# A change to a kernel

A Trainium2 kernel in raw Bass. Each change is traced through the code before it is run; then its result is given, and at the end why.

## The inputs

From the reference program:

~~~python
D_MODEL = 1024
BATCH = 1
SEQ = 256
DEPTH = 2
GRID_W = 64
ROPE_THETA = 10000.0
Q_BLOCK = 128
EPS = 1e-6
PLE_DIM = 256
MLA_HEADS = 8
MLA_Q_LORA = 256
MLA_KV_LORA = 128
MLA_NOPE = 64
MLA_ROPE = 32
MLA_V = 64
GLA_HEADS = 4
GLA_DK = 64
GLA_DV = 128
GLA_GATE_RANK = 16
GLA_GATE_NORM = 16.0
GLA_CHUNK = 64
GQA_HEADS = 16
GQA_KV_HEADS = 4
GQA_HEAD_DIM = 64
N_EXPERTS = 16
EC_CAPACITY_FACTOR = 2
EXPERT_FF = 1024
D_MIX = MLA_HEADS * MLA_V + GLA_HEADS * GLA_DV
EVEN_SPLITS = (MLA_Q_LORA, MLA_KV_LORA, MLA_ROPE,
               GLA_HEADS * GLA_DK, GLA_HEADS * GLA_DK, GLA_HEADS * GLA_DV,
               2 * GLA_GATE_RANK, GLA_HEADS * GLA_DV)
ODD_SPLITS = (GQA_HEADS * GQA_HEAD_DIM, GQA_KV_HEADS * GQA_HEAD_DIM, GQA_KV_HEADS * GQA_HEAD_DIM)
N_EVEN = (DEPTH + 1) // 2
N_ODD = DEPTH // 2
DEEPNORM_ALPHA = (2.0 * DEPTH) ** 0.25
DEEPNORM_BETA = (8.0 * DEPTH) ** -0.25
HEAD_DIM = 64
RET_HEADS = (3 * D_MODEL // 8) // HEAD_DIM
RET_CHUNK = 256
MOBA_TOPK = 3
def setup_inputs(seed=0):
    out = dict(first_inputs(seed))
    for name, value in second_inputs(seed + 1).items():
        if name != "x":
            out[name + "_2"] = value
    return out
def setup_inputs(seed=0):
    import zlib
    import numpy as np
    out = dict(_drawn_inputs(seed))
    spreads = {}
    factors = {'mla_q_norm': 8.0,
     'mla_kv_norm': 8.0,
     'gla_gate_w_fwd': 3.378,
     'gla_gate_b_fwd': 6.922,
     'gla_gate_w_bwd': 3.218,
     'gla_gate_b_bwd': 6.989,
     'gla_norm': 8.0,
     'gqa_q_norm': 8.0,
     'gqa_k_norm': 8.0,
     'ple_gate_b': 8.0,
     'ffn1_norm_2': 3.975,
     'conv_b_2': 2.946,
     'conv_ln_g_2': 28.35,
     'conv_ln_b_2': 26.001,
     'ffn2_norm_2': 5.069,
     'final_norm_2': 7.46,
     'mix_norm_2': 3.729}
    for name, (base, spread) in spreads.items():
        noise = np.random.default_rng([zlib.crc32(name.encode()), seed]).standard_normal(out[name].shape)
        drawn = base * np.exp(spread * noise) if base else spread * noise
        out[name] = __import__('jax').numpy.asarray(drawn.astype(out[name].dtype))
    for name, factor in factors.items():
        out[name] = (out[name] * factor).astype(out[name].dtype)
    return out
~~~

## The kernel

This version passes the check below. Parts that the changes do not touch are left out, as marked.

~~~python
import concourse.bass as bass
import concourse.mybir as mybir
import numpy as np
from concourse.alu_op_type import AluOpType as ALU
F32 = mybir.dt.float32
BF16 = mybir.dt.bfloat16
I32 = mybir.dt.int32
F32R = mybir.dt.float32r
ACT = mybir.ActivationFunctionType
AX = mybir.AxisListType.X
P = 128
SEQ = 256
TILES = SEQ // P
D = 1024
DC = D // P
# ... lines 16 to 40 left out
EXPERTS, FF, PLE_DIM = 16, 1024, 256
# ... lines 42 to 44 left out
FIRST, ASIDE, SPARE_PART = 2, 5, 3
# ... lines 46 to 54 left out
MIX_UNITS = [(4 * RW + 3 * MW, 2 * CONV_W), (0, RW), (RW, RW), (2 * RW, RW), (4 * RW, MW), (4 * RW + MW, MW),
# ... lines 56 to 67 left out
    same = (m // CHUNK) == (l // CHUNK)
# ... lines 69 to 104 left out
class WeightStream:
    def __init__(self, nc, ring):
        self.ring = ring
        self.arrived = [nc.alloc_semaphore(f"weights_arrived_{s}") for s in range(WEIGHT_SLOTS)]
        self.used = nc.alloc_semaphore("weights_used")
        self.units, self.value = [], []
        self.total = [0] * WEIGHT_SLOTS
        self.issued = self.taken = 0
        self.aside = []
    def add(self, loads, index, n_loads=1):
        slot = len(self.units) % WEIGHT_SLOTS
        self.total[slot] += 16 * n_loads
        self.units.append((loads, index))
        self.value.append(self.total[slot])
# ... lines 119 to 121 left out
    def slot(self, u):
        return self.ring[:, u % WEIGHT_SLOTS, :]
    def load(self, sp, u, index):
        for dst, src in self.units[u][0](self.slot(u), index):
            sp.dma_start(dst, src).then_inc(self.arrived[u % WEIGHT_SLOTS], 16)
    def issue(self, sp, upto=None):
        for u in range(self.issued, min(self.taken + WEIGHT_SLOTS, len(self.units)) if upto is None else upto):
            if u >= WEIGHT_SLOTS:
                sp.wait_ge(self.used, u - WEIGHT_SLOTS + 1)
            self.load(sp, u, self.units[u][1])
            self.issued = u + 1
    def wait(self, pe, u):
        pe.wait_ge(self.arrived[u % WEIGHT_SLOTS], self.value[u])
def columns_of(w, n0, width):
    return w[:, n0:n0 + width].rearrange("(c p) n -> p c n", p=P)
def plan_weights(nc, stream, t):
    def matrix(w, n, leading=0, units=None):
# ... lines 139 to 141 left out
        for n0, width in units:
# ... lines 143 to 146 left out
            stream.add(loads, n0)
    def up_projections(slot, _):
        uq = slot[:, 0:2 * MLA_HEADS * MLA_QK].rearrange("p (c n) -> p c n", c=2)
        ukv = slot[:, 2 * MLA_HEADS * MLA_QK:2 * MLA_HEADS * MLA_QK + D]
        return [(uq, t["w_uq"][0].rearrange("(c p) n -> p c n", p=P)), (ukv, t["w_ukv"][0])]
    def ple_projection(slot, layer):
        return [(slot[:, 0:2 * D].rearrange("p (c n) -> p c n", c=2),
                 t["ple_w"][layer].rearrange("(c p) n -> p c n", p=P))]
    def experts(layer):
        def up_half(name, which):
            def loads(slot, e):
                w = t[name][layer, bass.ds(e, 1)].rearrange("e (p h c) f -> p (e h) (c f)", p=P, h=2)
                return [(slot, w[:, which, :])]
            return loads
        def down_half(which):
            def loads(slot, e):
                w = t["w2"][layer, bass.ds(e, 1)].rearrange("e (k p r) n -> p (e k) (r n)", p=P, r=4)
                return [(slot, w[:, which, :])]
            return loads
        def gate_half(slot, n0):
# ... lines 167 to 174 stand in the diff
    def ffn(which, layer):
        wg, wu, wd = (t[f"ffn{which}_{k}_2"] for k in ("wg", "wu", "wd"))
        def up(slot, f0):
            halves = slot.rearrange("p (h c f) -> p h c f", h=2, c=DC)
            return [(halves[:, h], w[layer, :, bass.ds(f0, FG)].rearrange("(c p) f -> p c f", p=P))
                    for h, w in enumerate((wg, wu))]
        def down(slot, f0):
            return [(slot[:, 0:2 * D].rearrange("p (c n) -> p c n", c=2),
                     wd[layer, bass.ds(f0, FG), :].rearrange("(c p) n -> p c n", p=P))]
        for i in range(F_GROUPS):
            stream.add(up, i * FG, 2)
            stream.add(down, i * FG)
    for layer in range(DEPTH):
        if layer % 2 == 0:
            matrix(t["w_in_even"][0], EVEN_IN, units=EVEN_UNITS)
            stream.add(up_projections, 0, 2)
            for _ in range(EVEN_BLANKS):
                stream.add(lambda slot, _: [], 0, 0)
# ... lines 193 to 199 stand in the diff
        matrix(t["w_in_2"][layer], IN_2, units=MIX_UNITS)
        for _ in range(MIX_BLANKS):
            stream.add(lambda slot, _: [], 0, 0)
        matrix(t["w_out_2"][layer], D)
        ffn(2, layer)
def build_program(nc, t, out):
    address = {}
    def sb(name, *dims, dtype=F32):
        made = nc.alloc_sbuf_tensor(name, [P, *dims], dtype)
        address[name] = nc.sbuf_base - int(np.prod(dims)) * (2 if dtype == BF16 else 4)
        return made
    ring = sb("weight_ring", WEIGHT_SLOTS, SLOT)
    spare_unit = sb("spare_unit", SLOT)
    x = sb("x", TILES, D)
# ... lines 214 to 216 left out
    ln_params = sb("ln_params", 2, D)
# ... lines 218 to 228 left out
    stat = sb("stat", 128)
# ... lines 230 to 243 left out
    assert PLE_IN_AT + TILES * PLE_DIM + 2 * SEQ == REST_AT + TILES * D
    in_chunks = lambda tile: tile.rearrange("p (q c) -> p q c", c=DC)
    even_quarters = over("even_quarters", "x_cols", 0, 2, D)
    gate_quarters = ((even_quarters[:, 0, :], even_quarters[:, 1, :]),
                     (over("quarter_hi", "arena", ONE_HOT_AT, D)[:, :], over("quarter_lo", "arena", RANKS_AT, D)[:, :]))
# ... lines 249 to 252 left out
    down_hi, down_lo = over("down_hi", "arena", 8192, 2, D), over("down_lo", "arena", 10240, 2, D)
# ... lines 254 to 263 left out
    stream = WeightStream(nc, ring)
# ... lines 265 to 306 left out
        for layer in range(DEPTH):
# ... lines 308 to 395 left out
    def columns_ready(engine, c=DC - 1):
# ... lines 397 to 399 left out
    def to_columns(block, src, high, low, first_high, load, first_low=None, rows_ready=None, cast_first=False,
# ... lines 401 to 406 left out
        def _(sp):
            load(sp)
# ... lines 409 to 424 left out
    class PartedProducts:
        def __init__(self, first, n, x_high, x_low, banks, parts=w_parts, freed=None,
                     x_made=None, tile_done=None, columns=None, after=None, halves_first=False):
            self.first, self.n, self.x_high, self.x_low, self.banks, self.freed = first, n, x_high, x_low, banks, freed
            self.w_hi, self.w_lo = parts
# ... lines 430 to 445 left out
        def part_high(self, act, i, half):
            k = self.order.index((i, half))
            if half == 0:
                stream.wait(act, self.first + i)
# ... lines 450 to 453 left out
        def part_low(self, dve, i, half):
            k, src = self.order.index((i, half)), self.raw(i, half)
            dve.wait_ge(self.high.sem, self.at(self.high, k + 1))
            dve.tensor_tensor(self.w_lo[:, k % 2, 0:src.shape[-1]], src, self.w_hi[:, k % 2, 0:src.shape[-1]].bitcast(F32),
                              ALU.subtract).then_inc(self.low.sem if half == 0 else stream.used, 1)
        def first_high(self, act):
            self.part_high(act, 0, 0), self.part_high(act, 0, 1)
        def products(self, pe, i, only=None, between=None, between_tile=TILES - 1):
            width = self.width(i)
            for half in (range(2) if only is None else (only,)):
# ... lines 464 to 466 left out
                for w_part, x_parts in ((high, (self.x_high, self.x_low)), (low, (self.x_high,))):
# ... lines 468 to 473 left out
                    else:
                        pe.wait_ge(stream.used, self.first + i + 1)
# ... lines 476 to 495 left out
        def wait(self, engine, i):
            engine.wait_ge(self.done.sem, self.at(self.done, self.order.index((i, 1)) + 1))
# ... lines 498 to 501 left out
        return PartedProducts(stream.taken, n, x_hi, x_lo, banks, freed=signal("projection_kept"))
    def project(block, job, dst, leading=0, extra=None, activated=None, more_loads=None):
# ... lines 504 to 508 left out
        def _(sp):
            stream.issue(sp)
# ... lines 511 to 513 left out
        def _(pe):
            for k in range(2 * units):
                job.products(pe, k // 2, k % 2)
                extra.get("tensor", nothing)(pe, k)
        @block.scalar
        def _(act):
            def keep(i):
                job.wait(act, i)
                n0 = i * BANK - leading if i * BANK >= leading else n - leading + i * BANK
                for a in range(TILES):
                    bank = ps[:, banks[(TILES * i + a) % len(banks)], 0:job.width(i)]
                    split, function = activated.get(n0, (0, None))
# ... lines 526 to 531 left out
            for k in range(2 * units):
# ... lines 533 to 536 left out
                extra.get("scalar", nothing)(act, k)
            keep(units - 1)
        @block.vector
        def _(dve):
            for k in range(2 * units):
                job.part_low(dve, k // 2, k % 2)
                extra.get("vector", nothing)(dve, k)
# ... lines 544 to 549 left out
    def inverse_root(pool, dst, sums, count):
        n = dst.shape[-1]
        pool_chain.link(pool, pool.tensor_scalar(dst, sums, 1.0 / count, EPS, ALU.mult, ALU.add))
        return pool.tensor_tensor(dst, dst, half_power[:, 0:n], ALU.pow)
    def rotate(engine, first, second, cos, sin, scratch, chain=dve_chain):
# ... lines 555 to 560 left out
        return engine.tensor_tensor(second, fs, sc, ALU.add)
# ... lines 562 to 566 left out
    def layer_norm_steps(dve, source, y, stats, wanted, got):
        by_halves = lambda row: row.rearrange("p (h d) -> p h d", h=2)
        for a in range(TILES):
# ... lines 570 to 574 left out
            dve.scalar_tensor_tensor(out=x[:, a, :], in0=y[:, a, :], scalar=stats[:, a, 14:15],
                                     in1=ln_params[:, 1, :], op0=ALU.mult, op1=ALU.add).then_inc(x_written.sem, 2)
    def layer_norm_roots(pool, stats, wanted, got):
        for a in range(TILES):
            pool.wait_ge(wanted.sem, wanted.at(a + 1))
            root = stats[:, a, 14:15]
            pool_chain.link(pool, pool.tensor_scalar(root, stats[:, a, 13:14], 1.0, EPS, ALU.mult, ALU.add))
# ... lines 582 to 608 left out
    def mix_out_norm(block, layer, attended=None, begun=None):
        wanted, got, first_tile = (signal(s) for s in ("root_wanted", "root_ready", "first_tile_summed"))
        job = begun or PartedProducts(stream.take(2), D, x_hi, mix_lo, range(4), x_made=signal("mix_parts_made"),
# ... lines 612 to 614 left out
        y = Arena(NORM_ROWS_AT).take(TILES, D)
        stats = stat[:, 0:32].rearrange("p (a k) -> p a k", a=TILES)
        @block.sync
        def _(sp):
# ... lines 619 to 621 left out
            stream.issue(sp)
# ... lines 623 to 651 left out
        def _(dve):
# ... lines 653 to 660 left out
            for h in range(2):
                cols = slice(h * BANK, (h + 1) * BANK)
                for a in range(TILES):
                    if (h, a) == (1, 0):
                        dve.wait_ge(first_tile.sem, first_tile.at(1))
                    else:
                        job.wait(dve, h)
                    dve_chain.link(dve, dve.scalar_tensor_tensor(out=y[:, a, cols], in0=x[:, a, cols], scalar=ALPHA,
                                                                 in1=ps[:, job.banks[2 * h + a], :], op0=ALU.mult, op1=ALU.add))
# ... lines 670 to 681 left out
    def attention(block, heads, q_of, k_of, v_of, mix_head, scale, masked, mem, beside=None, row_scale=None,
# ... lines 683 to 699 left out
        def _(sp):
            stream.issue(sp)
# ... lines 702 to 744 left out
        def _(dve):
            def peaks(h):
                dve.wait_ge(scores.sem, scores.at(h + 1))
                src = ps[:, bank(h), :].rearrange("p (a k) -> p a k", a=TILES)
                if masked:
# ... lines 750 to 752 left out
                    for a in range(TILES):
                        last = dve.tensor_tensor(e_buf[:, h % deep, a, a * P:(a + 1) * P],
                                                 src[:, a, a * P:(a + 1) * P], causal, ALU.add)
# ... lines 756 to 839 left out
    def even_mixer(block):
# ... lines 841 to 860 left out
        sums, roots = stat[:, 0:4], stat[:, 4:8]
        gla_sums, gla_roots = stat[:, 8:16], stat[:, 16:24]
# ... lines 863 to 866 left out
        def blank_ready(engine, i):
            engine.wait_ge(stream.used, first + i + 1)
# ... lines 869 to 903 left out
        def load(sp):
            stream.issue(sp, first + 2)
            for dst, src in ((rope_mla[:, :, :, :], t["c_rope_mla"].rearrange("(a p) k f -> p a k f", p=P)),
                             (norm_cols[:, 0:2], t["mla_q_norm"][0].rearrange("(c p) -> p c", p=P)),
                             (norm_cols[:, 2:3], t["mla_kv_norm"][0].rearrange("(c p) -> p c", p=P))):
                sp.dma_start(dst, src, allow_slow_non_contiguous=True).then_inc(latent_loads.sem, 16)
            stream.issue(sp, first + 3)
            stream.load(sp, up_unit, stream.units[up_unit][1])
            stream.issue(sp, up_unit)
            stream.issued = up_unit + 1
            load_params(sp, (chunk_masks[:, :, :], t["c_chunk_masks"]))
            sp.wait_ge(cleared.sem, cleared.at(1))
            load_params(sp, (gate_w[0:RANK, 0:width], t["gla_gate_w_fwd"][0]),
                        (gate_w[RANK:2 * RANK, width:], t["gla_gate_w_bwd"][0]),
                        (gate_w[2 * RANK:2 * RANK + 1, 0:width], t["gla_gate_b_fwd"]),
                        (gate_w[2 * RANK:2 * RANK + 1, width:], t["gla_gate_b_bwd"]),
                        (gla_gain, spread(t["gla_norm"][0])),
                        (rope_gqa[:, :, :, :], t["c_rope_gqa"].rearrange("(a p) k f -> p a k f", p=P)))
            load_routers(sp)
            load_spare_unit(sp, 0)
            stream.issue(sp, blanks[-1] + 1)
        to_columns(block, x, x_hi, x_lo, job.first_high, load, idle=(10, 0, 12))
        out_job = PartedProducts(stream.take(2), D, x_hi, mix_lo, (0, 1, 4, 5), x_made=signal("mix_parts_made"),
# ... lines 927 to 1017 left out
        def up_products(pe, a):
            if a == 0:
                pe.wait_ge(taken.sem, taken.at(1))
                stream.wait(pe, up_unit)
# ... lines 1022 to 1025 left out
            ukv = w[:, 2 * MLA_HEADS * MLA_QK:2 * MLA_HEADS * MLA_QK + D]
# ... lines 1027 to 1046 left out
        def rotate_keys(dve):
# ... lines 1048 to 1051 left out
            parts = [scratch[:, i, 0:TILES * half].rearrange("p (a f) -> p a f", a=TILES) for i in range(4)]
            dve_chain.link(dve, rotate(dve, kpe[:, :, 0:half], kpe[:, :, half:], rope_mla[:, :, 0, :],
                                       rope_mla[:, :, 1, :], parts))
# ... lines 1055 to 1103 left out
        def take_logits(dve):
# ... lines 1105 to 1108 left out
            dve.scalar_tensor_tensor(out=soft, in0=log_a, scalar=-2.0, in1=logits, op0=ALU.mult,
                                     op1=ALU.add).then_inc(logits_taken.sem, 1)
# ... lines 1111 to 1200 left out
        def add_scores(dve):
            dve.wait_ge(masked.sem, masked.at(4))
            for hh in range(2):
                dve.tensor_tensor(att[:, hh], att[:, hh], att_back[:, hh], ALU.add).then_inc(masked.sem, 1)
        updates = [(d, pr, hh, n) for par in (0, 1) for d in range(2) for pr in range(pairs)
                   for n in range(par, N_CHUNKS, 2) if n != (N_CHUNKS - 1 if d == 0 else 0) for hh in range(2)]
# ... lines 1207 to 1225 left out
        def run_states(dve):
            order = {0: range(0, N_CHUNKS - 1), 1: range(N_CHUNKS - 1, 0, -1)}
            for step in range(N_CHUNKS - 1):
                for d in range(2):
# ... lines 1230 to 1233 left out
                    for pr in range(pairs):
                        if step == 0:
                            last = dve.tensor_copy(state[:, d, pr, nxt, :], update_at[d, pr, n])
                        else:
                            last = dve.scalar_tensor_tensor(
                                out=state[:, d, pr, nxt, :], in0=state[:, d, pr, n, :],
                                scalar=grow[:, d, pr, end:end + 1], in1=update_at[d, pr, n], op0=ALU.mult, op1=ALU.add)
# ... lines 1241 to 1343 left out
        def _(act):
            def keep(i):
                job.wait(act, i)
# ... lines 1347 to 1390 left out
        def _(dve):
# ... lines 1392 to 1408 left out
            dve.wait_ge(up_ready.sem, up_ready.at(TILES))
            dve.memset(stat[:, 24:25], 0.0).then_inc(stream.used, 1)
            normalise(dve, 0), normalise(dve, 1)
            tail_keys(dve)
            peaks(dve, 2), peaks(dve, 3)
            decay_columns(dve, 0)
            normalise(dve, 2), normalise(dve, 3)
            decay_columns(dve, 1)
            peaks(dve, 4), peaks(dve, 5)
            store(dve, 0)
# ... lines 1419 to 1424 stand in the diff
            add_scores(dve)
# ... lines 1426 to 1432 stand in the diff
            norm_outputs(dve, 1)
            dve.wait_ge(outs.sem, outs.at(TILES))
            dve.memset(stat[:, 24:25], 0.0).then_inc(stream.used, 2)
            dve.wait_ge(mix_kept.sem, mix_kept.at(2))
        @block.gpsimd
        def _(pool):
            pool.memset(gate_w, 0.0).then_inc(cleared.sem, 1)
            pool.wait_ge(cleared.sem, cleared.at(1))
            pool_chain.link(pool, pool.memset(lr_cols[2 * RANK:2 * RANK + 1, :], 1.0))
            pool.wait_ge(squared.sem, squared.at(2 * TILES))
# ... lines 1443 to 1446 left out
        def _(sp):
            norm_rows(sp)
            stream.issue(sp, out_job.first + 2 + EVEN_BLANKS)
# ... lines 1450 to 1462 left out
    class PositionTables:
# ... lines 1464 to 1468 left out
        def reduce_angles(self, dve):
# ... lines 1470 to 1480 left out
            dve_chain.link(dve, dve.tensor_scalar(turns, angle, 1.0 / two_pi, magic, ALU.mult, ALU.add))
            dve_chain.link(dve, dve.tensor_scalar(turns, turns, -magic, None, ALU.add))
            for c in (c1, c2, c3):
                dve_chain.link(dve, dve.scalar_tensor_tensor(out=angle, in0=turns, scalar=-c, in1=angle,
                                                             op0=ALU.mult, op1=ALU.add))
# ... lines 1486 to 1493 left out
    def odd_mixer(block):
# ... lines 1495 to 1510 left out
        def load(sp):
            tile_ready(sp, 1)
            load_params(sp, (ln_params[:, 0, :], spread(t["ln1_g"][1])), (ln_params[:, 1, :], spread(t["ln1_b"][1])),
                        (causal, t["c_causal"]), (group_mean, t["c_group_mean"]))
            load_spare_unit(sp, 1)
        to_columns(block, x, x_hi, x_lo, lambda act: None, load, rows_ready=tile_ready, idle=(18, 6, 0),
# ... lines 1517 to 1524 left out
        def stat_of(g, base):
            return stat[:, base + 16 * g:base + 16 * g + TILES * count[g]]
# ... lines 1527 to 1533 left out
        def sum_heads(dve, g):
            n = TILES * count[g]
            dve.wait_ge(squared.sem, squared.at(g + 1))
            dve.tensor_reduce(stat_of(g, 0), squares[:, 0:n * HD].rearrange("p (h d) -> p h d", d=HD), AX,
                              ALU.add).then_inc(summed.sem, 1)
        def root_heads(pool, g):
# ... lines 1540 to 1542 left out
            pool_chain.link(pool, pool.tensor_scalar(root, stat_of(g, 0), a, b, ALU.mult, ALU.add))
# ... lines 1544 to 1553 left out
        def rotate_heads(dve, g):
# ... lines 1555 to 1568 left out
            return dve.tensor_tensor(second, fs, sc, ALU.add)
# ... lines 1570 to 1691 left out
        def rotate_last(dve):
            dve.wait_ge(squared.sem, squared.at(3))
            dve.tensor_tensor(last_first, last_fc, last_ss, ALU.subtract)
            dve.tensor_tensor(last_second, last_fs, last_sc, ALU.add).then_inc(rotated.sem, 1)
# ... lines 1696 to 1709 left out
    def experts(block, layer, next_high, next_low=None):
# ... lines 1711 to 1721 left out
        rest = mem.take(TILES, D)
# ... lines 1723 to 1728 left out
        partial = mem.take(D)
# ... lines 1730 to 1734 left out
        bias = mem.take(D)
# ... lines 1736 to 1741 left out
        first_tokens = Arena(RANKS_AT).take(DC, FIRST, CAP)
        first_four = Arena(ROUTER_AT + 2 * DC * EXPERTS).take(FIRST, TILES, QUADS, CAP)
        second_partial = mix_cols.rearrange("p c q -> p (c q)")[:, 0:D]
        first_back = Arena(ROUTER_AT + 2 * DC * EXPERTS).take(FIRST, SEQ)
        assert ROUTER_AT + 2 * DC * EXPERTS + FIRST * SEQ <= GATE_LOW_AT
        router = routers[:, layer]
        tops = stat[:, 32:64]
        gate_hi, gate_lo = gate_parts
        router_high, router_low_kept = signal("router_high_kept"), signal("router_low_kept")
        mixed = signal("half_products_done")
        ple_v, ple_vk = signal("ple_values_ready"), signal("ple_values_kept")
        ple_unit = stream.take(1)
        ple_banks = [SPARE_BANK, 6, 4, 5]
        summed_rows = signal("root_wanted")
# ... lines 1756 to 1764 stand in the diff
                    last = pe.matmul(ps[:, ple_banks[i], :], p_cols[:, c, a * P:(a + 1) * P],
                                     w[:, c, h * BANK:(h + 1) * BANK], start=c == 0, stop=c == 1)
                last.then_inc(stream.used if i == 3 else ple_v.sem, 1)
        def keep_ple(act, i):
            h, a = ple_places[i]
            if i == 3:
                act.wait_ge(stream.used, ple_unit + 1)
            else:
                act.wait_ge(ple_v.sem, ple_v.at(i + 1))
# ... lines 1774 to 1807 left out
        def load(sp):
            sp.wait_ge(mixed.sem, mixed.at(0))
            if layer == 0:
                load_odd_constants(sp)
            load_params(sp, (slots, spread(t["c_slots"])),
                        (bias, spread(t["ple_gate_b"][layer:layer + 1, :])))
        block.sync(load)
# ... lines 1815 to 1826 left out
        @block.scalar
        def _(act):
            act.wait_ge(routers_loaded.sem, 16 * DEPTH)
            act.wait_ge(mixed.sem, mixed.at(0))
            act.copy(router_hi[:, :, :], router).then_inc(router_high.sem, 1)
            keep_ple(act, 0), keep_ple(act, 1)
            keep_tile_high(act, 0), keep_tile_high(act, 1)
        @block.vector
        def _(dve):
            keep_tile_low(dve, 0), keep_tile_low(dve, 1)
# ... lines 1837 to 1844 stand in the diff
            if end in GATE_BEHIND:
                gate_units.append(stream.take(1))
        logits, affs, turned, ranked, turned_back, hot, gathered, kept, four, spread_s = (signal(s) for s in (
            "logits_ready", "affinities_ready", "affinities_turned", "slots_ranked", "slots_turned", "one_hot_ready",
            "tokens_gathered", "gathered_kept", "four_hot_ready", "one_hot_turned"))
        logit_kept = signal("logit_rows_kept")
        exped, maxed = signal("router_exps"), signal("router_max")
        spread_kept, ones_made = signal("one_hot_kept"), signal("ones_made")
        quarter_high, quarter_low, quarter_read = (signal(s) for s in (
# ... lines 1854 to 1858 left out
        used = stream.used
# ... lines 1860 to 1863 left out
        aside_arrived = [signal(f"aside_unit_{i}_arrived") for i in range(ASIDE)]
        FIRST_BANK, TURN_BANK = 4, 6
        REPEATS = 2
        first_chunks = ps[:, FIRST_BANK:FIRST_BANK + 4, :].rearrange("p b (d u s) -> p (b d) u s", d=2, s=FIRST * CAP)
# ... lines 1868 to 1871 left out
        def quarter_raw(h, q):
            return stream.slot(gate_units[h])[:, q * D:(q + 1) * D]
# ... lines 1874 to 1878 left out
        def up(pe, slot_unit, arrival, tokens=tokens_now, aside=0, zeros=0):
            for k in range(4):
# ... lines 1881 to 1885 left out
                else:
                    unit = place_of(slot_unit + k)
# ... lines 1888 to 1895 left out
                last.then_inc(aside_used.sem if k < aside else used, 1)
        def down(pe, slot_unit, arrival, at, zeros=0, aside=4):
# ... lines 1898 to 1906 left out
            for k in range(2):
                if k > 0:
                    more_zeros(pe, zeros)
                if 4 + k < aside:
                    w = [part[:, r * D:(r + 1) * D].rearrange("p (h n) -> p h n", h=2) for part in aside_places[4 + k]
                         for r in range(part.shape[-1] // D)]
                    pe.wait_ge(aside_arrived[4 + k].sem, aside_arrived[4 + k].at(16 * len(aside_places[4 + k])))
                else:
                    unit = place_of(slot_unit + 4 + k)
                    slot = stream.slot(unit)
                    w = [slot[:, r * D:(r + 1) * D].rearrange("p (h n) -> p h n", h=2) for r in range(4)]
# ... lines 1918 to 1923 left out
                last.then_inc(aside_used.sem if 4 + k < aside else used, 1)
# ... lines 1925 to 1956 left out
        def gate_products(pe, h):
            for q in range(QUARTERS):
# ... lines 1959 to 1961 left out
                for w_part, x_parts in ((high, (gate_hi, gate_lo)), (low, (gate_hi,))):
                    if w_part is low and q < QUARTERS - 1:
                        pe.wait_ge(quarter_low.sem, quarter_low.at((QUARTERS - 1) * h + q + 1))
                    elif w_part is low:
                        pe.wait_ge(used, gate_units[h] + 1)
# ... lines 1967 to 1973 left out
        def activate(act, at, slot_unit, count, aside=False):
            if aside:
                act.wait_ge(aside_used.sem, aside_used.at(2))
            else:
                act.wait_ge(used, count(slot_unit + 2))
# ... lines 1979 to 1982 left out
        def keep_first(act, slot_unit, count, partial=partial):
            act.wait_ge(used, count(slot_unit + 6))
            act.copy(partial[:, 0:BANK], ps[:, 6, :]).then_inc(part_0.sem, 1)
        def part_quarter_high(act, h, q):
            k = QUARTERS * h + q
            if q == 0:
                stream.wait(act, gate_units[h])
# ... lines 1990 to 1992 left out
        def part_quarter_low(dve, h, q):
# ... lines 1994 to 1996 left out
            dve.tensor_tensor(low, quarter_raw(h, q), high.bitcast(F32),
                              ALU.subtract).then_inc(quarter_low.sem if q < QUARTERS - 1 else used, 1)
# ... lines 1999 to 2002 left out
        def gate_values(dve, h):
            cols = slice(h * BANK, (h + 1) * BANK)
            dve.wait_ge(quarter_read.sem, quarter_read.at(QUARTERS * (h + 1)))
            for a in range(TILES):
                dve.tensor_tensor(ps[:, 6 + a, :], ps[:, 6 + a, :], bias[:, cols], ALU.add).then_inc(biased.sem, 1)
# ... lines 2008 to 2012 left out
            for a in range(TILES):
                last = dve.scalar_tensor_tensor(out=rest[:, a, cols], in0=x[:, a, cols], scalar=ALPHA,
                                                in1=rest[:, a, cols], op0=ALU.mult, op1=ALU.add)
            last.then_inc(ple_added.sem, 1)
        def hide(dve, at, slot_unit, count, aside=False):
# ... lines 2018 to 2020 left out
            else:
                dve.wait_ge(used, count(slot_unit + 4))
            dve.tensor_tensor(hidden, silu_g, ps[:, 5, 0:QW], ALU.mult).then_inc(hid.sem, 1)
        def keep_second(dve, slot_unit, count, partial=partial):
            dve.wait_ge(used, count(slot_unit + 6))
# ... lines 2026 to 2034 left out
        def gather_first(pe):
            for a in range(TILES):
                for c in range(DC):
                    last = pe.matmul(first_chunks[:, c, 0:REPEATS], in_chunks(x[:, a, :])[:, :, c],
                                     one_hot[:, a, 0:FIRST * CAP].bitcast(F32).rearrange("p (u s) -> p u s", u=1)
                                     .broadcast_to([P, REPEATS, FIRST * CAP]),
# ... lines 2041 to 2062 left out
        def turn_first(pe):
            pe.wait_ge(four.sem, four.at(TILES))
            for i in range(FIRST):
# ... lines 2066 to 2108 left out
        def _(sp):
            stream.issue(sp, early[0] + 5)
# ... lines 2111 to 2117 left out
            issue_early(sp)
            if layer == DEPTH - 1:
                load_gains(sp, t["ffn1_norm_2"][0])
            stream.issue(sp, loops[0][2])
            for n, (expert, count, unit) in enumerate(loops):
                with sp.Fori(0, count) as e:
                    for k in range(6):
                        sp.wait_ge(used, e * 6 + (unit + k + 1 - WEIGHT_SLOTS))
                        stream.load(sp, unit + k, e + expert)
                stream.issued = unit + 6 * count
                if n < GATE_HALVES:
                    stream.issue(sp, gate_units[n] + 1)
            sp.wait_ge(aside_used.sem, aside_used.at(ASIDE))
            for row, name in enumerate(("ln2_g", "ln2_b")):
                sp.dma_start(ln_params[:, row, :], spread(t[name][layer])).then_inc(norm_rows.sem, 16)
            stream.issue(sp)
        @block.tensor
        def _(pe):
# ... lines 2136 to 2157 left out
            at = [at_early(n) for n in range(FIRST)]
            idle_products(pe, 2, 0)
            tokens_for(pe, at[0])
            up(pe, early[0], arrived_early, first_tokens[:, :, 0])
# ... lines 2162 to 2164 left out
            down(pe, early[0], arrived_early, at[0])
            up(pe, early[1], arrived_early, first_tokens[:, :, 1], ASIDE)
# ... lines 2167 to 2169 left out
            down(pe, early[1], arrived_early, at[1], aside=ASIDE)
            gather(pe, range(6, DC))
            turn_back(pe, range(1, 4))
            at.append(at_early(FIRST))
            tokens_for(pe, at[2])
            up(pe, third, arrived_early)
# ... lines 2176 to 2182 left out
            down(pe, third, arrived_early, at[2])
# ... lines 2184 to 2201 left out
        def _(act):
# ... lines 2203 to 2206 left out
            act.copy(first_tokens.rearrange("p c e s -> p c (e s)"), first_chunks[:, :, 0]).then_inc(token_set.sem, FIRST)
            at = [at_early(n) for n in range(FIRST)]
            activate(act, at[0], early[0], fixed)
            act.wait_ge(spread_s.sem, spread_s.at(1))
            act.copy(first_back, ps[:, TURN_BANK, :].rearrange("p (e q) -> p e q", e=FIRST)
                     ).then_inc(back_set.sem, FIRST)
            keep_hidden(act, at[0])
            keep_first(act, early[0], fixed)
            activate(act, at[1], early[1], fixed, aside=True)
# ... lines 2216 to 2218 left out
            keep_first(act, early[1], fixed, second_partial)
            keep_back(act, range(1, 4))
            at.append(at_early(FIRST))
            activate(act, at[2], third, fixed)
            keep_back(act, range(4, EXPERTS // 2))
            keep_hidden(act, at[2])
            keep_first(act, third, fixed)
# ... lines 2226 to 2238 left out
        def _(dve):
# ... lines 2240 to 2248 left out
            dve_chain.link(dve, dve.tensor_reduce(total, aff, AX, ALU.add))
# ... lines 2250 to 2260 left out
            dve.tensor_tensor_scan(rank[0:EXPERTS, :], ones[0:EXPERTS, :],
                                   chosen[0:EXPERTS, :], 0.0, ALU.mult, ALU.add).then_inc(ranked.sem, 1)
# ... lines 2263 to 2269 left out
            make_hot(dve, range(FIRST))
            make_hot(dve, range(FIRST, EXPERTS))
            dve.wait_ge(hot.sem, hot.at(2))
            make_four(dve, first_four, range(FIRST))
            at = [at_early(n) for n in range(FIRST)]
            hide(dve, at[0], early[0], fixed)
            keep_second(dve, early[0], fixed)
            dve.wait_ge(aside_used.sem, aside_used.at(2))
            make_four(dve, four_hot[:, FIRST:], range(FIRST, EXPERTS))
            hide(dve, at[1], early[1], fixed, aside=True)
            keep_second(dve, early[1], fixed, second_partial)
            at.append(at_early(FIRST))
            hide(dve, at[2], third, fixed)
            keep_second(dve, third, fixed)
# ... lines 2284 to 2295 left out
        def _(pool):
# ... lines 2297 to 2300 left out
            def set_tokens(e, count):
                pool.wait_ge(used, count)
                pool.tensor_copy(tokens_now.rearrange("p c (u s) -> p c u s", u=1),
                                 picked_cols[:, :, bass.ds(e, 1), :]).then_inc(token_set.sem, 1)
            def set_back(e, count):
                pool.wait_ge(used, count)
# ... lines 2307 to 2309 left out
            set_tokens(FIRST, third - 2)
            pool.wait_ge(spread_kept.sem, spread_kept.at(EXPERTS // 2 - 1))
            set_back(FIRST, third + 1)
# ... lines 2313 to 2323 left out
        norm_rows.advance(32), aside_used.advance(ASIDE)
        for s, parts in zip(aside_arrived, aside_places):
            s.advance(16 * len(parts))
# ... lines 2327 to 2334 left out
        stats = stat[:, 0:32].rearrange("p (a k) -> p a k", a=TILES)
# ... lines 2336 to 2355 left out
    square_roots, half_roots = (stat[:, at:at + TILES] for at in (114, 116))
    half_sums = stat[:, 118:118 + 2 * TILES].rearrange("p (a h) -> p a h", a=TILES)
    square_sums = stat[:, 112:112 + TILES].rearrange("p (a u) -> p a u", u=1)
    squared = signal("tiles_squared")
    def square_half(act, a, h, at=SQUARES_AT):
        half_ready(act, a, h)
        act.activation(Arena(at + a * D + h * BANK).take(BANK), x[:, a, h * BANK:(h + 1) * BANK], ACT.Square,
                       accum_out=half_sums[:, a, h:h + 1]).then_inc(squared.sem, 1)
    def tile_roots(pool):
        pool.wait_ge(squared.sem, squared.at(2 * TILES))
        pool_chain.link(pool, pool.tensor_tensor(square_sums, half_sums[:, :, 0:1], half_sums[:, :, 1:2], ALU.add))
        return inverse_root(pool, square_roots, square_sums.rearrange("p a u -> p (a u)"), D)
    def rms_columns(block, next_gains, banks, squares_at=SQUARES_AT, idle=(0, 0, 0), idle_bank=SPARE_BANK,
# ... lines 2369 to 2373 left out
        def _(sp):
            stream.issue(sp)
# ... lines 2376 to 2416 left out
    def first_ffn_high(act):
        stream.wait(act, stream.taken)
        act.copy(up_hi[:, 0], ffn_up_weights(stream.taken)[:, :, :, 0:P]).then_inc(signal("up_high_kept").sem, 1)
    def first_ffn_low(dve, after=0):
# ... lines 2421 to 2424 left out
    def ffn(block, next_gains, banks, next_high=None, next_low=None, idle=(0, 0, 0),
# ... lines 2426 to 2432 left out
        used = stream.used
# ... lines 2434 to 2446 left out
        def down_weights(k):
            return stream.slot(first + k // 2 * 2 + 1)[:, k % 2 * D:(k % 2 + 1) * D]
# ... lines 2449 to 2454 left out
        assert stream.issued == first + WEIGHT_SLOTS
        def all_steps(engine, step, last, between=None):
# ... lines 2457 to 2467 left out
        def _(sp):
            def reload(u, r):
                sp.wait_ge(used, r * WEIGHT_SLOTS + (u - WEIGHT_SLOTS + 1))
# ... lines 2471 to 2476 left out
            stream.issued = first + WEIGHT_SLOTS * (loads + 1)
            stream.issue(sp)
        @block.tensor
        def _(pe):
# ... lines 2481 to 2486 left out
            def down(k, r):
# ... lines 2488 to 2507 left out
                else:
                    pe.wait_ge(used, shifted(r, body, first + k // 2 * 2 + 2))
# ... lines 2510 to 2518 left out
            def up(k, r):
# ... lines 2520 to 2528 left out
                for h, w_part, c in products:
                    if (h, c) == (0, 0) and w_part is up_lo:
                        if f == 0:
                            pe.wait_ge(lo_up.sem, shifted(r, body // 2, lo_up.at(k // 2 + 1)))
                        else:
                            pe.wait_ge(used, shifted(r, body, first + k // 2 * 2 + 1))
# ... lines 2535 to 2578 left out
        def _(dve):
            def low_up(k, r):
                dve.wait_ge(hi_up.sem, shifted(r, body, hi_up.at(k + 1)))
                dve.tensor_tensor(up_lo[:, k % 2], up_weights(k), up_hi[:, k % 2].bitcast(F32), ALU.subtract
                                  ).then_inc(lo_up.sem if k % 2 == 0 else used, 1)
            def low_down(k, r):
                dve.wait_ge(hi_down.sem, shifted(r, body, hi_down.at(k + 1)))
                dve.tensor_tensor(down_lo[:, k % 2], down_weights(k), down_hi[:, k % 2].bitcast(F32), ALU.subtract
                                  ).then_inc(lo_down.sem if k % 2 == 0 else used, 1)
            def hidden_parts(k, r):
                f = k % 2
                def join(h, joint):
                    dve.wait_ge(up_done.sem, shifted(r, 2 * body, up_done.at(2 * k + 1 + h)))
                    dve.tensor_reduce(joint[:, f, :], ps[:, 4 + 2 * f + h, :].rearrange("p (t q) -> p q t", t=2), AX,
                                      ALU.add).then_inc(joined.sem, 1)
# ... lines 2594 to 2623 left out
            for k, (a, h) in enumerate(TILES_FIRST):
# ... lines 2625 to 2629 left out
                dve.scalar_tensor_tensor(out=x[:, a, cols], in0=ps[:, 2 * h + a, :], scalar=half_roots[:, a:a + 1],
                                         in1=x[:, a, cols], op0=ALU.mult, op1=ALU.add).then_inc(x_written.sem, 1)
# ... lines 2632 to 2638 left out
    def mixer_products():
        return PartedProducts(stream.taken, IN_2, x_hi, x_lo, MIXER_BANKS,
                              parts=w_parts[::-1], freed=signal("projection_kept"), columns=MIX_UNITS)
    def first_mixer_high(act):
        mixer_products().part_high(act, 0, 0)
    def second_mixer(block, layer):
# ... lines 2645 to 2692 left out
        out_job = PartedProducts(stream.take(2), D, x_hi, mix_lo, (0, 1, 4, 5), parts=w_parts[::-1],
                                 x_made=signal("mix_parts_made"), tile_done=signal("first_tile_summed"), after=job,
                                 halves_first=True)
        def blank_ready(engine, i):
            engine.wait_ge(stream.used, blanks[i] - WEIGHT_SLOTS + 1)
# ... lines 2698 to 2705 left out
        ret_sums, ret_roots = (stat[:, 64 + 16 * i:64 + 16 * i + TILES * RET_HEADS] for i in range(2))
        @block.sync
        def _(sp):
            by_head = t["c_decay"].rearrange("h a p q -> p h a q")
            sp.dma_start(early_decay.rearrange("p h (a q) -> p h a q", a=TILES), by_head[:, 0:4]).then_inc(decay_loaded.sem, 16)
            stream.issue(sp, blanks[0] + 1)
            sp.dma_start(late_decay.rearrange("p h (a q) -> p h a q", a=TILES), by_head[:, 4:6]).then_inc(decay_loaded.sem, 16)
            stream.issue(sp)
# ... lines 2714 to 2735 left out
        def add_taps(dve, first_tap, past):
            if first_tap == 0:
                dve.wait_ge(conv_kept.sem, conv_kept.at(1))
            for j in range(first_tap, past):
                for c in range(2):
# ... lines 2741 to 2743 left out
                    if j == 0:
                        last = dve.tensor_scalar(acc[:, c, :], window, tap_cols[:, c, 0:1],
                                                 tap_cols[:, c, KERNEL:KERNEL + 1], ALU.mult, ALU.add)
                    else:
                        last = dve.scalar_tensor_tensor(out=acc[:, c, :], in0=window, scalar=tap_cols[:, c, j:j + 1],
                                                        in1=acc[:, c, :], op0=ALU.mult, op1=ALU.add)
                    last.then_inc(tapped.sem, 1)
        MEAN_BANK, VARIANCE_BANK, ROOT_BANK = 3, 7, 3
        group_roots = stat[:, 96:96 + 4 * TILES].rearrange("p (c a g u) -> p c a g u", c=2, a=TILES, u=1)
# ... lines 2753 to 2774 left out
        def take_variances(dve):
            dve.wait_ge(variances.sem, variances.at(1))
            dve.tensor_scalar(group_roots.rearrange("p c a g u -> p (c a g u)"), ps[:, VARIANCE_BANK, 0:4 * TILES], EPS,
                              None, ALU.add).then_inc(conv_rooted.sem, 1)
# ... lines 2779 to 2908 left out
        def mix_outputs(dve):
            job.wait(dve, len(MIX_UNITS) - 1)
# ... lines 2911 to 3027 left out
        def _(act):
            def keep(i):
                job.wait(act, i)
# ... lines 3031 to 3083 left out
        def _(dve):
# ... lines 3085 to 3134 left out
            dve.memset(stat[:, 24:25], 0.0).then_inc(stream.used, MIX_BLANKS)
# ... lines 3136 to 3156 left out
    def mix_out(block, job):
# ... lines 3158 to 3166 left out
        def _(dve):
            part_mix(dve, 1)
            job.part_low(dve, 0, 1), job.part_low(dve, 1, 1)
            for h in range(2):
                if h == 1:
                    first_ffn_low(dve)
                for a in range(TILES):
                    if (h, a) == (1, 0):
                        dve.wait_ge(first_tile.sem, first_tile.at(1))
                    else:
                        job.wait(dve, h)
                    cols = slice(h * BANK, (h + 1) * BANK)
                    dve.tensor_tensor(x[:, a, cols], x[:, a, cols], ps[:, job.banks[2 * h + a], :],
                                      ALU.add).then_inc(x_written.sem, 1)
        job.close()
        job.x_made.advance(2), x_closed(HALVES_FIRST), first_tile.advance(1)
    def final_norm(block):
        normed, gained = Arena().take(TILES, D), Arena(TILES * D).take(BANK)
# ... lines 3185 to 3206 left out
        def _(pool):
            params_ready(pool)
            pool.tensor_scalar(ln_params[:, 0, :], ln_params[:, 0, :], D ** 0.5, None, ALU.mult).then_inc(gains.sem, 1)
            for a in range(TILES):
                root = roots[:, a:a + 1]
                pool.wait_ge(squared.sem, squared.at(2 * a + 2))
                pool_chain.link(pool, pool.tensor_scalar(root, half_sums[:, a, 0:1], half_sums[:, a, 1:2], EPS * D,
                                                         ALU.add, ALU.add))
# ... lines 3215 to 3236 left out
        for layer in range(DEPTH):
# ... lines 3238 to 3252 left out
def kernel(**inputs):
# ... lines 3254 to 3260 left out
    out = nc.dram_tensor("out", (1, SEQ, D), F32, kind="ExternalOutput").ap()
# ... lines 3262 to 3264 left out
~~~

## The check

Each version is built for the chip and then run in the instruction-level simulator with its race detector on. The run must end, and the outputs must be finite and agree with the reference within bounds. A version can fail by a data race, a semaphore race, a deadlock, NaN or inf, wrong values, a read of memory that it has not written, or a refusal by the build. The simulator fills memory that was never written with NaN and refuses most reads of bytes that still belong to an earlier tile. The race detector takes semaphore waits and drains, with what follows from them, as order. Queue order serves between TensorE's matmuls and transposes, except in the row-tile case below; on another engine it does not order a compute instruction's write after an earlier compute instruction's read, whatever the distance. It also counts as data races, when nothing orders them, two engines on one PSUM bank and 32-partition quadrant, reads included; two matmuls from different row tiles of one tiling mode into one bank and quadrant; and two Pool instructions in which different Q7 cores both read or both write the same 16 partitions, the cores being counted from each operand's start partition. A wait on an engine's compute instruction covers its earlier compute instructions. Most reads of SBUF or PSUM bytes last written under another tensor's name are refused, padding included.

## Change 1, to the kernel above

~~~diff
--- before.py
+++ after.py
@@ -167,8 +167,14 @@
             return [(slot.rearrange("p (c n) -> p c n", c=DC), columns_of(t["ple_gate_w"][layer], n0, BANK))]
         parts = [up_half("w1", 0), up_half("w1", 1), up_half("w3", 0), up_half("w3", 1), down_half(0), down_half(1)]
         stream.aside.append([part(None, 1)[0][1] for part in parts[0:ASIDE]])
-        for e in range(EXPERTS):
-            for part in parts[ASIDE if e == 1 else 0:]:
+        stream.add(parts[0], 0)
+        stream.add(ple_projection, layer)
+        for part in parts[1:5]:
+            stream.add(part, 0)
+        stream.add(parts[5], 1)
+        stream.add(parts[5], 0)
+        for e in range(FIRST, EXPERTS):
+            for part in parts:
                 stream.add(part, e)
             if e in GATE_BEHIND:
                 stream.add(gate_half, GATE_BEHIND.index(e) * BANK)
@@ -193,7 +199,6 @@
         else:
             matrix(t["w_in_odd"][0], ODD_IN, 2 * KV_HEADS * HD)
         matrix(t["w_o"][layer], D)
-        stream.add(ple_projection, layer)
         experts(layer)
     for layer in range(DEPTH):
         ffn(1, layer)
@@ -1419,6 +1424,7 @@
             mask_scores(dve, 0)
             normalise(dve, 4), normalise(dve, 5)
             peaks(dve, 6), peaks(dve, 7)
+            dve.memset(stat[:, 24:25], 0.0).then_inc(stream.used, 1)
             store(dve, 1)
             normalise(dve, 6), normalise(dve, 7)
             mask_scores(dve, 1)
@@ -1426,7 +1432,7 @@
             store(dve, 2)
             run_states(dve)
             dve.wait_ge(stored.sem, stored.at(MLA_HEADS // 2))
-            dve.memset(stat[:, 24:25], 0.0).then_inc(stream.used, 2)
+            dve.memset(stat[:, 24:25], 0.0).then_inc(stream.used, 1)
             part_mix(dve, 0)
             out_job.part_low(dve, 0, 0), out_job.part_low(dve, 1, 0)
             norm_outputs(dve, 0)
@@ -1756,9 +1762,9 @@
         ple_places = [(h, a) for h in range(2) for a in range(TILES)]
         def ple_products(pe, wanted):
             if 0 in wanted:
-                stream.wait(pe, ple_unit)
+                stream.wait(pe, ple_unit + 1)
                 pe.wait_ge(ple_kept.sem, ple_kept.at(0))
-            w = stream.slot(ple_unit)[:, 0:2 * D].rearrange("p (c n) -> p c n", c=2)
+            w = stream.slot(ple_unit + 1)[:, 0:2 * D].rearrange("p (c n) -> p c n", c=2)
             for i in wanted:
                 h, a = ple_places[i]
                 for c in range(2):
@@ -1837,8 +1843,14 @@
         close_columns()
         early = [stream.take(6), stream.take(6 - ASIDE) - ASIDE]
         third = stream.take(6)
-        place_of = lambda u: u
-        issue_early = lambda sp: stream.issue(sp, early[0] + 6)
+        swapped = {early[0]: ple_unit, early[0] + 5: early[0] + 6, early[1] + 5: early[0] + 5}
+        place_of = lambda u: swapped.get(u, u)
+        def issue_early(sp):
+            sp.wait_ge(stream.used, ple_unit + 1)
+            stream.load(sp, early[0] + 6, 0)
+            sp.wait_ge(stream.used, ple_unit + 2)
+            stream.load(sp, early[0] + 5, 1)
+            stream.issued = early[0] + 7
         loops, gate_units = [], []
         for begin, end in zip((FIRST, *GATE_BEHIND, EXPERTS - 2), (*GATE_BEHIND, EXPERTS - 2, EXPERTS - 1)):
             loops.append((begin + 1, end - begin, stream.take(6 * (end - begin))))
~~~

### Trace

1. Hunks in order.
 - `experts(layer)` unit list: unit order becomes w1 half 0 (expert 0), PLE projection, parts 1 to 4 (expert 0), `parts[5]` with index 1, `parts[5]` with index 0, then experts from `FIRST`.
 - The earlier `stream.add(ple_projection, layer)` is removed.
 - `even_mixer` vector queue: a new `memset` on `stat[:, 24:25]` increments `stream.used` by 1 after `peaks(dve, 7)`.
 - The later memset increments by 1 instead of 2.
 - `ple_products`: wait and slot move to `ple_unit + 1`.
 - `swapped`/`place_of` remap three units. `issue_early` loads two units out of order and sets `stream.issued`.

2. Numbering. Let P = `ple_unit`. `early[0] = stream.take(6)` gives P+1. `early[1] = stream.take(6 - ASIDE) - ASIDE` takes one unit, P+7, and gives P+2. `third` is P+8, and `loops[0][2]` is P+14. The old list had 1+6+1 = 8 units before expert 2; the new one has 1+1+4+1+1 = 8. Totals agree, so later unit numbers do not move.

3. Contents now: P = part 0 e0; P+1 = PLE; P+2 to P+5 = parts 1 to 4 e0; P+6 = part 5 of expert 1; P+7 = part 5 of expert 0. The map is P+1→P, P+6→P+7, P+7→P+6.
 - `up(pe, early[0], ...)` takes k=0 at P and k=1..3 at P+2..P+4.
 - `down` takes P+5, then `place_of(P+6)` = P+7, which is expert 0.
 - Expert 1 uses aside places for its first five parts, then `place_of(P+7)` = P+6, which is expert 1.
 Data and consumer agree.

4. `WEIGHT_SLOTS` is not printed. The Fori body loads `unit + k` with a static slot while the expert advances by six units per trip, so its value must divide 6. `even_mixer` issues its projection units and `up_unit` before the blanks wait on used units. There `blank_ready` waits for `first + i + 1`, matching a six-slot ring, and `issue_early` puts P+7 where P+1 was and P+6 where P was. Six slots it is.

5. Does the moved `used` increment disturb the counts? The sum of the two memsets is still 2, both on the vector queue, before `out_job.part_low`. With first the mixer's first unit, the up unit gives first+6, the new memset first+7, the next first+8, the last two first+10. P waits for `P - 6 + 1` = first+7 when P = first+12. That count is met earlier than before. What lives in blank 0 at that time is in left-out lines, so whether that release is early stays undecided here.

6. Arrival values. Each unit has one load, so `value` rises by 16 per unit of a slot. Slot P%6 receives P, P+6, P+12; slot (P+1)%6 receives P+1, P+7, P+13. The swapped issue order touches different slots, so within each slot the order stands. `stream.wait(pe, ple_unit + 1)` matches the PLE unit.

7. Initial loads. `stream.issue(sp)` in `mix_out_norm` reaches `taken + 6` = P+6 exclusive. `stream.issue(sp, early[0] + 5)` has the same bound P+6, so neither loads P+6 early. Closed.

8. `issue_early`. PLE's last product increments `used` to P+1, after which P+7 is written over PLE's slot; its reader has finished. Expert 0's k=0 raises it to P+2, having read unit P, after which P+6 goes into slot P%6. Both waits name the right reader. `stream.issued = early[0] + 7` = P+8.

9. Next: `stream.issue(sp, loops[0][2])`, units P+8 to P+13, each after `sp.wait_ge(self.used, u - WEIGHT_SLOTS + 1)`. Consumption in tensor queue order, with count reached and slot read:
 - k=1: P+3, slot of P+2.
 - k=2: P+4, slot of P+3.
 - k=3: P+5, slot of P+4.
 - down k=0: P+6, slot of P+5.
 - down k=1 of expert 0: P+7, slot of P+7, that is (P+1)%6.
 - down k=1 of expert 1: P+8, slot of P+6, that is P%6.
 Refills:
 - P+8 waits for P+3, slot (P+2)%6: matched.
 - P+9, P+10, P+11 wait for P+4, P+5, P+6: matched.
 - P+12 waits for P+7, slot P%6.
 - P+13 waits for P+8, slot (P+1)%6: safe.

10. Is slot P%6 free when `used` is P+7? That count is given by expert 0's last down product, which read slot (P+1)%6. Slot P%6 still holds unit P+6, expert 1's `parts[5]`, read only by `down(pe, early[1], arrived_early, at[1], aside=ASIDE)` at k=1. Between lie all of expert 1's `up` and its first down half, and these increment `aside_used`, not `used`. Only after the k=1 products does `last.then_inc(...)` raise `used` to P+8.

11. Does another wait hold the sync queue? From P+8 to P+12 the printed `issue` waits on `used` only, and `aside_used` is waited for after the loops. So the DMA for P+12 (part 4 of expert 2) may start at P+7 and write the slot that the tensor engine has still to read. The Trainium skill on DMA says the ordering available is the completion semaphore, and semaphore waits happen on the issuing sequencer; nothing here waits for that reader. The old code consumed P+6 at count P+7, so its refill matched.

12. Remaining: `activate` and `keep_first` wait on counts E+2 and E+6 with E = P+1, unchanged and reached in the same order. `place_of` leaves P+8 and above alone. No count is missing, so a stop is not indicated.

13. Weighing: the refill of slot P%6 by P+12 is unordered with expert 1's last down product on every schedule, in both layers. The blank-0 release in step 5 is only possible and would be the same kind of fault. Wrong weights for expert 1 would be a consequence, but the race detector should name the unordered DMA write and matmul read first. The forecast is a data race.

Verdict before the run: it fails with a data race (chance of passing: 4 in 100).

### Result

The version failed with a data race.

~~~text
RaceCondition: Single-core race (core 0)
WRITE(weight_ring) without proper synchronization with prior op WRITE(weight_ring) that updates weights_arrived_0 to 48, but this WRITE only waited on weights_arrived_0 >= 32. Both are SDMA packets (numbered per (queue, engine) ring, over the whole run, in the order their producers registered them): prior is packets on HWDGE queue of SP (qSPDynamicHW) engines 0,1,2,3,4,5,6,7,8,9,10,11,12,13,14,15 (#46 on engine 0); current is packets on HWDGE queue of SP (qSPDynamicHW) engines 0,1,2,3,4,5,6,7,8,9,10,11,12,13,14,15 (#51 on engine 0): same ring (engine 0), but no packet from #46 up to (not inclu [cut]
Prior Instruction I-1472 :  SP DMACopy wait:S[weights_used]>=14 out=[dt.float32@weight_ring_set:[[24576, 128], [1, 4096]]] in=[dt.float32@in_w2_set+1572864:[[4096, 128], [1, 4096]]] queue=qSPDynamicHW mode=Copy oob_is_err=True cce_op=AluOpType.bypass single_packet=False ant_dge_precooked=True  update:S[weights_arrived_0]+=16
Current Instruction I-1482 :  SP DMACopy wait:S[weights_used]>=19 out=[dt.float32@weight_ring_set:[[24576, 128], [1, 4096]]] in=[dt.float32@in_w2_set+2097152:[[4096, 128], [1, 4096]]] queue=qSPDynamicHW mode=Copy oob_is_err=True cce_op=AluOpType.bypass single_packet=False ant_dge_precooked=True  update:S[weights_arrived_0]+=16
~~~

## Trying a fix

Steps 9 to 11 found this fault. With `ple_unit` 12, I-1472 loads unit 18, expert 1's `parts[5]`, after `weights_used` 14. I-1482 loads unit 24, expert 2's `parts[4]`, into slot 0 at 19, but slot 0's reader gives 20. The ring text is cut; a wait for 20 is missing.

~~~diff
--- before.py
+++ after.py
@@ -2131,4 +2131,6 @@
             if layer == DEPTH - 1:
                 load_gains(sp, t["ffn1_norm_2"][0])
+            stream.issue(sp, third + 4)
+            sp.wait_ge(used, third)
             stream.issue(sp, loops[0][2])
             for n, (expert, count, unit) in enumerate(loops):
~~~

Unit P+12 now waits for `used` at `third`, which is P+8, the count given by expert 1's last down product. That matmul has read slot P%6 and likely awaited its arrival count of 48. P+8 to P+11 keep their waits, and expert 1 needs none of the held loads, so no deadlock should follow. The early release of blank 0 rests on left-out lines, but the run got past its refill. A later hidden fault is the remaining risk. Chance of passing: 87 in 100.

The patched version passed the check.

The run confirms that the wait for `third` closes the fault and uncovers no other; the patched version was not run on a chip. It cures the fault: only unit P+12 is held longer, since P+13 already waited for P+8. Given up is the chance to start that one load at P+7. That the matmul awaits the arrival, and that blank 0's early release is safe, were guesses at left-out lines; the pass agrees with both.

## Why change 1 failed

A slot may be refilled only after a count raised by its last reader, who awaited the arrival, or by something ordered after that reader; by the Trainium skill on DMA, a shared ring does not order two writes, and the completion semaphore does. Before the change `place_of` was the identity, so the count in `issue` named that reader. A chip is open to harm: nothing keeps expert 2's weights from replacing expert 1's before they are read (not run).

The trace in hindsight. The forecast was right, and steps 9 to 11 decided it.

Step 13, "should name the unordered DMA write and matmul read first": the message names two DMA writes. Step 6, "Each unit has one load": `up_projections` is added with 2 and blanks with 0; it holds for the PLE and expert units. Its "within each slot the order stands" covers issue order only, and completion order is what failed.

Step 4's inferred six slots are confirmed by the row of 24576 = 6 x 4096. Step 5 rested on left-out lines; the patched version keeps that earlier release and passes.

To carry over. When a ring's units are consumed or loaded out of unit order, recheck for each refill that the count it waits for cannot be reached before the last reader of that slot has finished. The count may be that reader's own or a later one, as with P+13, which waits for P+8 though its slot's reader gives P+7.
